# A change to a kernel

A Trainium2 kernel in raw Bass. Each change is traced through the code before it is run; then its result is given, and at the end why.

## The inputs

From the reference program:

~~~python
D_MODEL = 1024
BATCH = 1
SEQ = 256
DEPTH = 2
N_MEM = 256
DN_HEADS = 4
DN_DK = 128
DN_DV = 128
DN_CONV = 4
DN_CHUNK = 64
SWA_HEADS = 8
SWA_KV_HEADS = 2
SWA_DH = 64
WINDOW = 128
XA_HEADS = 4
XA_DH = 128
D_FF = 2816
N_BRANCH = 3
BRANCH_W = 512
DEEPNORM_ALPHA = (2 * DEPTH) ** 0.25
DEEPNORM_BETA = (8 * DEPTH) ** -0.25
LN_EPS = 1e-5
RMS_EPS = 1e-6
NEG_INF = -1e30
IN_SPLITS = (DN_HEADS * DN_DK, DN_HEADS * DN_DK, DN_HEADS * DN_DV, DN_HEADS, DN_HEADS,
             DN_HEADS * DN_DV, SWA_HEADS * SWA_DH, SWA_KV_HEADS * SWA_DH, SWA_KV_HEADS * SWA_DH,
             XA_HEADS * XA_DH, N_BRANCH * D_MODEL)
D_IN = sum(IN_SPLITS)
VALUE_SEGMENTS = (2, 8)
GROUP_WIDTH = D_MODEL // 4
N_GROUPS = 5
MIX_WIDTH = N_GROUPS * GROUP_WIDTH
POOL_WINDOWS = (2, 4, 8, 16)
POOL_CH = GROUP_WIDTH // len(POOL_WINDOWS)
CONV_WIDTH = 31
SHORT_CONV_WIDTH = 3
DIFF_HEADS = 4
DIFF_HEAD_DIM = GROUP_WIDTH // (2 * DIFF_HEADS)
MEM_HEADS = 4
Q_BLOCK = 128
PEER_HEADS = 8
def setup_inputs(seed=0):
    out = dict(first_inputs(seed))
    for name, value in second_inputs(seed + 1).items():
        if name != "x":
            out[name + "_2"] = value
    return out
def setup_inputs(seed=0):
    import zlib
    import numpy as np
    out = dict(_drawn_inputs(seed))
    spreads = {}
    factors = {'mem': 4.434,
     'mem_ln_g': 8.0,
     'mem_ln_b': 8.0,
     'dn_a_log': 2.8,
     'dn_norm_w': 8.0,
     'swa_sinks': 8.0,
     'w_mem_kv': 3.291,
     'conv_ln_g_2': 5.393,
     'conv_ln_b_2': 5.619,
     'diff_qk_norm_2': 5.92,
     'diff_subln_2': 6.026,
     'mem_norm_2': 4.252,
     'mem_qk_norm_2': 4.002,
     'group_norm_2': 2.775,
     'norm_ffn_2': 7.8}
    for name, (base, spread) in spreads.items():
        noise = np.random.default_rng([zlib.crc32(name.encode()), seed]).standard_normal(out[name].shape)
        drawn = base * np.exp(spread * noise) if base else spread * noise
        out[name] = __import__('jax').numpy.asarray(drawn.astype(out[name].dtype))
    for name, factor in factors.items():
        out[name] = (out[name] * factor).astype(out[name].dtype)
    return out
~~~

## The kernel

This version passes the check below. Parts that the changes do not touch are left out, as marked.

~~~python
import math
from contextlib import ExitStack
import numpy as np
import concourse.bass as bass
from concourse import mybir
F32 = mybir.dt.float32
U32 = mybir.dt.uint32
ALU = mybir.AluOpType
ACT = mybir.ActivationFunctionType
AX = mybir.AxisListType
P = 128
D = 1024
KC = D // P
T = 256
TT = T // P
DEPTH = 2
F = 2816
FC = F // P
HEADS = 4
CHUNK = 64
SW_HEADS = 8
SW_DH = 64
ALPHA = (2 * DEPTH) ** 0.25
# ... lines 24 to 26 left out
BLOCKS = 16
SLAB = BLOCKS * P
RING = 3
BANKS = 3
GU_SLABS = FC
DOWN_SLABS = KC * FC // BLOCKS
# ... lines 33 to 38 left out
OUT_SLABS = 4
FFN1_AT = 0
MEM_AT = FFN1_AT + GU_SLABS + DOWN_SLABS
WIN_AT = MEM_AT + MEM_SLABS
BR_AT = WIN_AT + WIN_SLABS
OUT_AT = BR_AT + BR_SLABS
FFN2_AT = OUT_AT + OUT_SLABS
MEM_STATS_AT, GB_AT = 4, 12
SLABS = FFN2_AT + GU_SLABS + DOWN_SLABS
# ... lines 48 to 53 stand in the diff
CONST_AT = {name: P * i for i, name in enumerate(CONSTS)}
CHUNK_COL = P * len(CONSTS)
CONST_COLS = CHUNK_COL + 2
LN_G, LN_B = 0, 3 * KC
# ... lines 58 to 63 left out
PRM_COLS = SINKS + SW_HEADS
class Signal:
    def __init__(self, sem, per_layer, before=0):
        self.sem, self.per_layer, self.before = sem, per_layer, before
    def at(self, layer, n):
        return layer * self.per_layer + (self.before + n)
class Steps:
    def __init__(self, eng, sem):
        self.eng, self.sem, self.n = eng, sem, 0
    def did(self, instruction):
        instruction.then_inc(self.sem, 1)
        self.n += 1
    def join(self):
        self.eng.wait_ge(self.sem, self.n)
def signals_of(nc, stack, prefix=""):
    def sem(name):
        return stack.enter_context(nc.semaphore(prefix + name))
    def sig(name, per_layer, before=0):
        return Signal(sem(name), per_layer, before)
    def in_turn(name, *counts):
        one, at, all_ = sem(name), 0, sum(counts)
# ... lines 85 to 90 left out
def first_block(nc, stack, bank, x_tok, x_in, x_rows, stream, wba, params, mem_rows, mem_ln, ln_rows, consts):
    sem, sig, in_turn = signals_of(nc, stack)
    with ExitStack() as ctx:
        def sb(name, *shape):
            return ctx.enter_context(nc.sbuf_tensor(name, [P, *shape], F32))
        stat = bank[7]
        x = sb("x", KC, T)
        ring = sb("ring", RING, BLOCKS, P)
        hid = sb("hid", 24 * T)
        arena = sb("arena", 24 * T)
# ... lines 101 to 103 left out
        prm_all = sb("prm", DEPTH, PRM_COLS)
        wba_all = sb("wba_sb", DEPTH, KC * 2 * HEADS)
        memln = sb("memln", 2 * KC)
# ... lines 107 to 110 left out
        mem_n = sb("mem_n", KC, T)
        hidden = hid[:, 0:FC * T].rearrange("p (j t) -> p j t", t=T)
# ... lines 113 to 120 left out
        kT = sb("kT", HEADS, T)
        qT = sb("qT", HEADS, T)
        z = sb("z", HEADS, T)
        xaq = sb("xaq", HEADS, T)
        swq = sb("swq", HEADS, T)
# ... lines 126 to 132 left out
        dec = sb("dec", TT, HEADS, P)
        at_ = sb("at_", TT, HEADS, P)
        lt = sb("lt", TT, HEADS, P)
        X = sb("X", TT, HEADS, P)
        Y = sb("Y", TT, HEADS, P)
        Q = sb("Q", TT, HEADS, P)
        qkT = sb("qkT", TT, HEADS, P)
        kbe = sb("kbe", TT, HEADS, P)
        gb = ktail[:, :, :, :, :].rearrange("p a j h c -> p (a j h c)").rearrange("p (r d) -> p r d", d=D)
        vb = sb("vb", TT, HEADS, P)
        qdec = sb("qdec", TT, HEADS, P)
        o_dn = kT
        o_xa = sb("o_xa", HEADS, T)
        silu_sb = o_sw
        sm = sb("sm", 8, 16)
        vT = Q[:, :, :, :].rearrange("p a h c -> p (a h c)").rearrange("p (h t) -> p h t", t=T)
        gU = X
        bdiag = Y
        u_sb = dec
        wT = X
        v_new = Q[:, 0]
# ... lines 154 to 159 stand in the diff
        mem_loaded = sem("mem_loaded")
        gb_loaded = sig("gb_loaded", 48)
        slab_loaded = [sig(f"slab_loaded{k}", 16 * (SLABS // RING)) for k in range(RING)]
# ... lines 163 to 169 stand in the diff
        z_dve = sig("z_dve", 6, 2)
        z_act = sig("z_act", 6)
        zT_done = sig("zT_done", 6, 2)
        x_dve = sig("x_dve", 6, 2)
        x_act = sig("x_act", 6, 2)
        x_tok_ready = sig("x_tok_ready", 6)
# ... lines 176 to 217 left out
        def sync(sp, during_last):
# ... lines 219 to 223 left out
            sp.dma_start(x[:, :, :], x_in).then_inc(x_loaded, 16)
            for n in range(RING):
                fetch(n)
            sp.dma_start(y, mem_rows).then_inc(mem_loaded, 16)
            sp.dma_start(memln[:, :], mem_ln).then_inc(mem_loaded, 16)
            sp.dma_start(cst[:, :], consts).then_inc(in_loaded, 16)
            sp.dma_start(prm_all[:, :, :], params).then_inc(in_loaded, 16)
            sp.dma_start(wba_all[:, :, :], wba).then_inc(in_loaded, 16)
            sp.dma_start(x_tok[:, :, :], x_rows).then_inc(in_loaded, 16)
            for n in range(RING, DEPTH * SLABS):
                fetch(n)
                early = n - ((DEPTH - 1) * SLABS + FFN2_AT + 6)
                if 0 <= early < EARLY_LOADS:
                    if early == 0:
                        sp.wait_ge(slab_done.sem, slab_done.at(DEPTH - 1, FFN2_AT))
                    during_last(sp, early)
        def tensor(pe, during_last):
            mm = nc.tensor.matmul
            def slab(l, s):
                pe.wait_ge(slab_loaded[s % RING].sem, slab_loaded[s % RING].at(l, 16 * (s // RING + 1)))
                return ring[:, s % RING]
# ... lines 245 to 250 left out
            def x_waits(l, n, tt):
                pe.wait_ge(x_dve.sem, x_dve.at(l, 2 * n + tt + 1))
# ... lines 253 to 259 stand in the diff
                for c in range(KC):
                    last = nc.tensor.transpose(bank[b + c // 4][:, (c % 4) * P:(c % 4) * P + P],
                                               src[:, tt, c * P:c * P + P], c_("ident"))
                last.then_inc(zT_done.sem, 1)
            def by_rows(l, n, lhs, chunks, at, ready):
                slabs = chunks // 2
                def part(w, r, tt, half):
                    k = 2 * w + r
                    return mm(bank[3 + 2 * tt + half][:, :], lhs[:, k, tt * P:tt * P + P],
                              rows(w)[:, r * D + half * HALF:r * D + half * HALF + HALF],
                              start=(k == 0), stop=(k == chunks - 1))
# ... lines 271 to 280 left out
                tail = range(slabs - LAST, slabs)
                for w in tail:
                    slab(l, at + w)
                    for half in range(2):
# ... lines 285 to 287 left out
                        if w == tail[-1]:
                            last.then_inc(acc_done.sem, 1)
# ... lines 290 to 293 left out
                for w in tail[1:]:
                    for r in range(2):
                        last = part(w, r, 1, 0)
                last.then_inc(acc_done.sem, 1)
                if l < DEPTH - 1 or n < 2:
                    to_channels(l, n, 0, y)
                for w in tail[1:]:
# ... lines 301 to 311 stand in the diff
                        n = 2 * f - 1
                        for tt in range(TT):
                            if tt == 1:
                                to_channels(l, n, 1, y)
                            x_waits(l, n, tt)
                            for half in range(2):
                                for k in range(KC):
# ... lines 319 to 344 stand in the diff
                    for kk in range(4):
                        k = 4 * s + kk
                        for mt in range(TT):
                            last = mm(bank[2 if mt == 0 else 0][:, :], mem_n[:, k, mt * P:mt * P + P],
# ... lines 349 to 351 left out
                x_waits(l, 0, 1)
                pe.wait_ge(in_loaded, IN_ALL)
# ... lines 354 to 359 left out
                def project(w):
                    weights = slab(l, WIN_AT + w)
# ... lines 362 to 366 left out
                    if w != 12:
                        two_tiles(out, weights, x).then_inc(slab_done.sem, 1)
# ... lines 369 to 424 left out
                def gate_half(i):
# ... lines 426 to 430 left out
                    weights = ring[:, (WIN_AT + w) % RING]
# ... lines 432 to 630 left out
                for r in range(3 * KC):
# ... lines 632 to 634 left out
                    if r % 2 == 0 and use >= BANKS:
                        pe.wait_ge(mg_read.sem, mg_read.at(l, 2 * (use - BANKS) + 2))
                    for k in range(4):
                        last = mm(bank[use % BANKS][:, (r % 2) * T:(r % 2) * T + T], w4[:, 4 * (r % 4) + k, :],
                                  branch[r % 3][:, k, :], start=(k == 0), stop=(k == 3))
                    if r % 4 == 3:
                        last.then_inc(slab_done.sem, 1)
# ... lines 642 to 648 stand in the diff
                step.did(fn(eps[:, 2:3], eps[:, 0:1], ACT.Sqrt))
                step.join()
            def root(l, n, tt):
                act.wait_ge(ln_var.sem, ln_var.at(l, 2 * n + tt + 1))
                fn(sd[:, tt, 0:1], mv[:, tt, 1:2], ACT.Sqrt, bias=eps[:, 0:1]).then_inc(ln_std.sem, 1)
            def scaled(l, n, tt):
                root(l, n, tt)
# ... lines 656 to 665 stand in the diff
                act.wait_ge(in_loaded, IN_ALL)
# ... lines 667 to 685 stand in the diff
                root_table()
# ... lines 687 to 702 stand in the diff
                act.wait_ge(ba_done.sem, ba_done.at(l, 1))
                ba = stat[:, 0:4 * HEADS].rearrange("p (t n) -> p t n", t=TT)
# ... lines 705 to 718 left out
                def silu_tile(t):
                    act.wait_ge(conv_done.sem, conv_done.at(l, t + 1))
                    fn((kT, qT, vT)[t // 4][:, t % 4, :], conv[:, t % 2, :], ACT.Silu).then_inc(silu_done.sem, 1)
# ... lines 722 to 844 left out
                for h in range(SW_HEADS):
                    for qt in range(TT):
                        a, b = (0, P) if qt == 0 else (P, 3 * P)
                        n = SW_HEADS * qt + h
                        part = prob[:, h * 3 * P + a:h * 3 * P + b]
# ... lines 850 to 875 left out
                gate_sigmoid(7)
# ... lines 877 to 888 stand in the diff
                part = slice(half * HALF, half * HALF + HALF)
                step.join()
                v_stats = v.bn_stats(parts_bn[:, tt, half, :], y[:, tt, part])
                step.did(v_stats)
            def sums(l, n, tt):
                step.join()
                v.bn_aggr(mv[:, tt, :], parts_bn[:, tt, :, :]).then_inc(ln_var.sem, 1)
            def residual(l, n, tt, half, end):
                if l == 0 and n == 0:
                    dve.wait_ge(in_loaded, IN_ALL)
# ... lines 899 to 905 stand in the diff
                step.did(v.scalar_tensor_tensor(y[:, tt, part], x_tok[:, tt, part], ALPHA, bank[3 + 2 * tt + half][:, :],
                                                ALU.mult, ALU.add))
                half_sums(tt, half)
            def over_root(l, n, tt):
                dve.wait_ge(ln_std.sem, ln_std.at(l, 2 * n + tt + 1))
                step.did(v.reciprocal(sd[:, tt, 1:2], sd[:, tt, 0:1]))
                step.join()
            def scaled(l, n, tt, width):
                v.tensor_scalar(y[:, tt, 0:width], y[:, tt, 0:width], mv[:, tt, 0:1], sd[:, tt, 1:2], ALU.subtract,
                                ALU.mult).then_inc(z_dve.sem, 1)
            def scale_tile(l, n, tt):
                sums(l, n, tt)
                over_root(l, n, tt)
# ... lines 919 to 931 stand in the diff
                residual(l, n, 0, 0, end)
                residual(l, n, 0, 1, end)
                scale_tile(l, n, 0)
                if l == DEPTH - 1 and n == 2:
# ... lines 936 to 946 stand in the diff
                dve.wait_ge(gb_loaded.sem, gb_loaded.at(DEPTH - 1, 48))
                dve.wait_ge(z_dve.sem, z_dve.at(DEPTH - 1, 4 + tt + 1))
                row = x_tok[:, tt, 0:HALF]
                step.did(v.tensor_tensor(row, y[:, tt, 0:HALF], gb[:, 0, 0:HALF], ALU.mult))
                step.join()
                v.tensor_tensor(row, row, gb[:, 1, 0:HALF], ALU.add).then_inc(rows_by_dve, 1)
            def ffn(l, f, at):
                for j in range(GU_SLABS):
# ... lines 955 to 974 stand in the diff
            step.did(v.memset(vz[:, :, :, :], 0.0))
            step.did(v.memset(eps[:, 0:1], LN_EPS))
            step.did(v.memset(eps[:, 1:2], RMS_EPS))
            step.join()
# ... lines 979 to 986 stand in the diff
                                prm[:, DT_BIAS:DT_BIAS + HEADS].unsqueeze(1).broadcast_to([P, TT, HEADS]),
                                ALU.add).then_inc(a_shifted.sem, 1)
                dve.wait_ge(a_exp.sem, a_exp.at(l, 1))
                v.tensor_scalar(tiny[:, 3, :], tiny[:, 2, :], 1.0, None, ALU.add).then_inc(a_plus1.sem, 1)
# ... lines 991 to 1024 left out
                for t in range(3 * HEADS):
# ... lines 1026 to 1029 left out
                    src, acc = pad[:, w % 3, t % 2, :], conv[:, t % 2, :]
# ... lines 1031 to 1191 left out
                s3 = prob[:, 0:SW_HEADS * 3 * P].rearrange("p (h k) -> p h k", k=3 * P)
# ... lines 1193 to 1221 left out
                for r in range(3 * KC):
# ... lines 1223 to 1226 left out
                    dst = merged[:, j, :] if n == 0 else conv[:, j % 2, :]
                    v.tensor_tensor(dst, gates[:, r, :], half, ALU.mult).then_inc(mg_read.sem, 1)
                    if n > 0:
                        dve.wait_ge(mg_read.sem, mg_read.at(l, r + 1))
                        last = v.tensor_tensor(merged[:, j, :], merged[:, j, :], conv[:, j % 2, :], ALU.add)
                        if n == 1:
                            step.did(last)
                            step.join()
# ... lines 1235 to 1243 stand in the diff
                for n in range(3):
                    pool.wait_ge(gb_loaded.sem, gb_loaded.at(l, 16 * (n + 1)))
                    for tt in range(TT):
# ... lines 1247 to 1249 left out
                        part = slice(HALF if final else 0, D)
# ... lines 1251 to 1253 left out
                        g.tensor_tensor(row, row, gb[:, 1, part], ALU.add).then_inc(rows_by_pool if final else x_tok_ready.sem, 1)
# ... lines 1255 to 1270 left out
OUT_ORDER = (G_POOL, G_DIFF, G_MEM, G_SHORT, G_CONV)
# ... lines 1272 to 1321 left out
def second_block(nc, stack, bank, x_tok, stream, params, mem_rows, consts, keys, ffn_rows, peer_uv, out, rows_by_dve, rows_by_pool,
                 first_ident):
    sem, sig, in_turn = signals_of(nc, stack, "b_")
    with ExitStack() as ctx:
        def sb(name, *shape, dt=F32):
            return ctx.enter_context(nc.sbuf_tensor(name, [P, *shape], dt))
        stat = bank[7]
        edged = GT * (POOL_EDGE + T + POOL_EDGE)
        arena = sb("arena2", 68 * T + 3 * edged)
# ... lines 1331 to 1354 left out
        ring = sb("ring2", RING2, BLOCKS, P)
# ... lines 1356 to 1398 left out
        mem_loaded = sem("mem_loaded")
        in_loaded = sem("in_loaded")
# ... lines 1401 to 1407 left out
        slab_loaded = [sem(f"slab_loaded{k}") for k in range(RING2)]
        slab_done = sig("slab_done", SLABS2, RING2)
# ... lines 1410 to 1510 left out
            def slab(l, s):
                n = l * SLABS2 + s
                pe.wait_ge(slab_loaded[n % RING2], 16 * (n // RING2 + 1))
                return ring[:, n % RING2]
            def to_channels(l, n, tt):
                b = t_banks(l, n, tt)
                if n == 0:
                    pe.wait_ge(xz_dve.sem, xz_dve.at(l, tt + 1))
                    pe.wait_ge(xz_act.sem, xz_act.at(l, tt + 1))
                else:
                    pe.wait_ge(tok_ready.sem, tok_ready.at(l, tt + 1))
                for c in range(KC):
                    last = tr(bank[b[c // 4]][:, (c % 4) * P:(c % 4) * P + P], tok[:, tt, c * P:c * P + P], c_("ident"))
                last.then_inc(t_done.sem, 1)
# ... lines 1525 to 1690 left out
                def part(s, r, tt, half):
                    w = ring[:, (l * SLABS2 + S_OUT + s) % RING2].rearrange("p b n -> p (b n)")
                    return mm(bank[OUT_BANK[tt][half]][:, :], cat[:, 2 * OUT_ORDER[s] + r, tt * P:tt * P + P],
                              w[:, r * D + half * HALF:r * D + half * HALF + HALF],
                              start=(s == 0 and r == 0), stop=(s == N_GROUPS - 1 and r == 1))
# ... lines 1696 to 1852 left out
            def root_table():
                step.did(fn(eps[:, 2:3], eps[:, 0:1], ACT.Sqrt))
                step.join()
            def over_root(l, tt):
                act.wait_ge(r_ready.sem, r_ready.at(l, tt + 1))
                fn(tok[:, tt, HALF:D], x_tok[:, tt, HALF:D], ACT.Copy, scale=ss[:, tt, 2:3]).then_inc(xz_act.sem, 1)
            def by_channel(l, n, tt):
                act.wait_ge(t_done.sem, t_done.at(l, 2 * n + tt + 1))
                b = t_banks(l, n, tt)[1]
                if n == 0:
                    for c in range(4, KC):
                        last = fn(xn[:, c, tt * P:tt * P + P], bank[b][:, (c - 4) * P:(c - 4) * P + P], ACT.Copy,
                                  scale=prm[:, M_NORM + c:M_NORM + c + 1])
                else:
                    last = fn(xn[:, 4:8, tt * P:tt * P + P], bank[b][:, :].rearrange("p (c t) -> p c t", c=4), ACT.Copy)
                last.then_inc(xn_act.sem, 1)
# ... lines 1869 to 2058 left out
            def over_root(l, n, tt):
                dve.wait_ge(rms_std.sem, rms_std.at(l, 2 * n + tt + 1))
                v.reciprocal(ss[:, tt, 2:3], ss[:, tt, 1:2]).then_inc(r_ready.sem, 1)
                dve.wait_ge(r_ready.sem, r_ready.at(l, 2 * n + tt + 1))
                if n == 0:
                    v.tensor_scalar(tok[:, tt, 0:HALF], x_tok[:, tt, 0:HALF], ss[:, tt, 2:3], None, ALU.mult).then_inc(xz_dve.sem, 1)
                else:
                    stt(tok[:, tt, :], x_tok[:, tt, :], ss[:, tt, 2:3], gffn, ALU.mult, ALU.mult).then_inc(tok_ready.sem, 1)
# ... lines 2067 to 2302 left out
                def product(n):
                    tt, k, slot = n // TOPK % TT, n % TOPK, n % SLOTS
                    loaded = row_loaded[slot]
                    dve.wait_ge(loaded.sem, loaded.at(l, 16 * (n // SLOTS + 1)))
                    u = row_slot(n)[:, 0:D]
                    v.tensor_tensor_reduce(u, u, tok[:, tt, :], 1.0, 0.0, ALU.mult, ALU.add,
                                           dots[:, tt, k:k + 1]).then_inc(u_used.sem, 1)
# ... lines 2310 to 2400 left out
        for at, name in ((FFN1_AT, "ffn1"), (FFN2_AT, "ffn2")):
# ... lines 2402 to 2461 left out
        at = {S_POOL: 0, S_CONV: 256, S_GATE: 512, S_DQ: 768, S_DK: 1024, S_H: 1536, S_BG: 1792, S_CG: 2048, S_UM: 2304}
# ... lines 2463 to 2476 left out
        for at, name in ((M_NORM, "norm_mix_2"), (M_MEM, "mem_norm_2"), (M_PSCALE, "pool_scale_2"),
                         (M_CG, "conv_ln_g_2"), (M_CB, "conv_ln_b_2"), (M_GROUP, "group_norm_2")):
            cols = by_partition(a[name][l])
            o[:, at:at + cols.shape[1]] = cols
        for at, name, taps in ((M_DW, "conv_dw_2", TAPS), (M_SW, "sconv_w_2", S_TAPS)):
            o[:, at:at + GT * taps] = np.asarray(a[name][l]).reshape(taps, GT, P).transpose(2, 1, 0).reshape(P, GT * taps)
        for at, g in ((M_DQ, a["diff_qk_norm_2"][l][0]), (M_DK, a["diff_qk_norm_2"][l][1]), (M_SUB, a["diff_subln_2"][l]),
                      (M_MQ, a["mem_qk_norm_2"][l][0]), (M_MK, a["mem_qk_norm_2"][l][1])):
# ... lines 2485 to 2503 left out
        half = [np.minimum(t + w // 2, T) - np.maximum(t - w // 2, 0) for w in (2 << (2 * i), 4 << (2 * i))]
# ... lines 2505 to 2518 left out
        bank = [ctx.enter_context(nc.psum_tensor(f"bank{i}", [P, 512], F32)) for i in range(8)]
        x_tok = ctx.enter_context(nc.sbuf_tensor("x_tok", [P, TT, D], F32))
# ... lines 2521 to 2526 left out
        act_step, dve_step, pool_step = (ctx.enter_context(nc.semaphore(n)) for n in ("act_step", "dve_step", "pool_step"))
# ... lines 2528 to 2562 left out
~~~

## The check

Each version is built for the chip and then run in the instruction-level simulator with its race detector on. The run must end, and the outputs must be finite and agree with the reference within bounds. A version can fail by a data race, a semaphore race, a deadlock, NaN or inf, wrong values, a read of memory that it has not written, or a refusal by the build. The simulator fills memory that was never written with NaN and refuses most reads of bytes that still belong to an earlier tile.

## Change 1, to the kernel above

~~~diff
--- before.py
+++ after.py
@@ -48,6 +48,13 @@
 assert SLABS % RING == 0
 LAST = 3
 HALF = 512
+W_SLABS = GU_SLABS + DOWN_SLABS
+W_X, W_Y = (0, 1, 7), (6, 5, 2)
+W_ACC = {1: 0, 2: 1, 6: 3, 3: 4, 5: 6, 7: 5, 4: 2}
+LN_BANK = 3
+ACC_AT = (0, 6, 9)
+def seven_products(l, f):
+    return l < DEPTH - 1 or f == 0
 LEVELS = (1, 2, 4, 8, 16, 32)
 CONSTS = ["ident", "ones", "mean_dv", "cum", "same_chunk", "chunk0", "chunk1", "decay_bias"]
 CONSTS += [f"level{b}" for b in LEVELS] + ["sw_first", "sw_prev", "sw_own"]
@@ -154,6 +161,23 @@
         states = (Q[:, 1], sb("state_odd", HEADS, P))
         def c_(name, n=P):
             return cst[:, CONST_AT[name]:CONST_AT[name] + n]
+        def by_tile(t):
+            return t[:, :, :, :].rearrange("p a h c -> p (a h c)")
+        def by_head(t):
+            return t[:, :, :].rearrange("p h t -> p (h t)")
+        t_space = ((by_tile(dec), by_tile(at_)), (by_tile(lt), by_tile(X)), (by_head(z), by_head(o_xa)))
+        x_space = (by_tile(Y), by_tile(Q))
+        h_space = (by_tile(qkT), by_tile(kbe), by_tile(vb), by_tile(qdec), by_head(xaq), by_head(swq))
+        r_space = (by_head(kT), by_head(qT))
+        p1_sum, u2_sum, u3_sum = (arena[:, n * T:n * T + HALF] for n in (16, 18, 20))
+        def weight_sum(i, q):
+            return t_space[i % 3][(q - 1) // 2][:, (q - 1) % 2 * HALF:(q - 1) % 2 * HALF + HALF]
+        def x_sum(q):
+            return x_space[(q - 1) // 2][:, (q - 1) % 2 * HALF:(q - 1) % 2 * HALF + HALF].rearrange("p (k t) -> p k t", t=P)
+        def hidden_sums(pair, q):
+            return h_space[pair // 2].rearrange("p (a q t) -> p a q t", a=2, q=4)[:, :, q - 1, :]
+        def outputs_of(j):
+            return r_space[j % 2].rearrange("p (b t) -> p b t", t=P)
         in_loaded = sem("in_loaded")
         IN_ALL = 64
         x_loaded = sem("x_loaded")
@@ -163,7 +187,12 @@
         slab_done = sig("slab_done", SLABS, RING)
         silu_ready = sig("silu_ready", 2 * FC)
         hid_ready = sig("hid_ready", 2 * FC, BANKS)
-        acc_done = sig("acc_done", 9)
+        p1_copied = sig("p1_copied", 2 * (FC + 1))
+        gu_summed = sig("gu_summed", 2 * FC)
+        t_ready = sig("t_ready", 2 * W_SLABS)
+        xs_ready = sig("xs_ready", 8)
+        hs_ready = sig("hs_ready", 12)
+        acc_done = sig("acc_done", 15)
         ln_var = sig("ln_var", 6, 2)
         ln_std = sig("ln_std", 6, 2)
         ln_shift = sig("ln_shift", 6)
@@ -253,7 +282,7 @@
                 pe.wait_ge(x_act.sem, x_act.at(l, 2 * n + tt + 1))
             def to_channels(l, n, tt, src):
                 of_memory = l == 0 and n < 0
-                b = (3 if of_memory else 1) + 2 * tt
+                b = LN_BANK
                 pe.wait_ge(z_dve.sem, z_dve.at(l, 2 * n + tt + 1))
                 if not of_memory:
                     pe.wait_ge(z_act.sem, z_act.at(l, 2 * n + tt + 1))
@@ -301,11 +330,119 @@
                     for r in range(2):
                         last = part(w, r, 1, 1)
                     last.then_inc(slab_done.sem, 1)
+            def ffn_by_seven(l, f, at):
+                n, first = 2 * f - 1, l == 0 and f == 0
+                def free(j):
+                    if j >= BANKS:
+                        pe.wait_ge(gu_summed.sem, gu_summed.at(l, f * FC + j - BANKS + 1))
+                def first_tile(j):
+                    w, out = slab(l, at + j), bank[W_X[j % BANKS]]
+                    free(j)
+                    for at_k, lo in ((0, 0), (KC // 2, P)):
+                        for k in range(KC // 2):
+                            mm(out[:, lo:lo + P], w[:, at_k + k, :], x[:, at_k + k, 0:P], start=(k == 0), stop=(k == KC // 2 - 1))
+                def both_tiles(j):
+                    w, out_x, out_y = ring[:, (at + j) % RING], bank[W_X[j % BANKS]], bank[W_Y[j % BANKS]]
+                    free(j)
+                    pe.wait_ge(t_ready.sem, t_ready.at(l, f * W_SLABS + j + 1))
+                    def t_of(q):
+                        return weight_sum(j, q).rearrange("p (k n) -> p k n", n=P)
+                    def product(out, weights, rhs):
+                        for k in range(KC // 2):
+                            last = mm(out, weights[:, k, :], rhs[:, k, :], start=(k == 0), stop=(k == KC // 2 - 1))
+                        return last
+                    def sum_ready(m):
+                        if j == 0:
+                            pe.wait_ge(xs_ready.sem, xs_ready.at(l, 4 * f + m))
+                    product(out_y[:, 3 * P:4 * P], t_of(4), x[:, KC // 2:KC, P:T])
+                    sum_ready(1)
+                    product(out_y[:, P:2 * P], t_of(3), x_sum(3))
+                    sum_ready(2)
+                    product(out_y[:, 0:P], t_of(1), x_sum(1))
+                    sum_ready(3)
+                    product(out_x[:, 2 * P:3 * P], t_of(2), x_sum(2))
+                    sum_ready(4)
+                    product(out_y[:, 2 * P:3 * P], w[:, 3 * KC // 2:2 * KC, :], x_sum(4)).then_inc(slab_done.sem, 1)
+                if not first:
+                    x_waits(l, n, 0)
+                first_tile(0)
+                first_tile(1)
+                if not first:
+                    to_channels(l, n, 1, y)
+                first_tile(2)
+                if not first:
+                    x_waits(l, n, 1)
+                for j in range(GU_SLABS):
+                    if j >= BANKS:
+                        first_tile(j)
+                    both_tiles(j)
+                    if first and j == GU_SLABS // 2:
+                        pe.wait_ge(in_loaded, IN_ALL)
+                        to_channels(0, -1, 0, y)
+                    if first and j == GU_SLABS // 2 + 1:
+                        x_waits(0, -1, 0)
+                        to_channels(0, -1, 1, y)
+                if first:
+                    x_waits(0, -1, 1)
+                def product(w, i):
+                    pair = ring[:, (at + GU_SLABS + w) % RING].rearrange("p b n -> p (b n)")
+                    lo, hi = hidden[:, 2 * w, :], hidden[:, 2 * w + 1, :]
+                    if i == 1:
+                        lhs, rhs = lo[:, 0:P], pair[:, 0:HALF]
+                    elif i == 2:
+                        lhs, rhs = hi[:, 0:P], pair[:, D:D + HALF]
+                    elif i == 3:
+                        lhs, rhs = hidden_sums(w, 4)[:, w % 2, :], pair[:, D + HALF:2 * D]
+                    elif i == 4:
+                        lhs, rhs = hi[:, P:T], weight_sum(GU_SLABS + w, 4)
+                    else:
+                        q = {5: 1, 6: 2, 7: 3}[i]
+                        lhs, rhs = hidden_sums(w, q)[:, w % 2, :], weight_sum(GU_SLABS + w, q)
+                    return mm(bank[W_ACC[i]][:, :], lhs, rhs, start=(w == 0), stop=(w == DOWN_SLABS - 1))
+                def down_ready(w):
+                    slab(l, at + GU_SLABS + w)
+                    pe.wait_ge(hs_ready.sem, hs_ready.at(l, 6 * f + w // 2 + 1))
+                    pe.wait_ge(t_ready.sem, t_ready.at(l, f * W_SLABS + GU_SLABS + w + 1))
+                pe.wait_ge(gu_summed.sem, gu_summed.at(l, f * FC + GU_SLABS - 1))
+                for w in range(DOWN_SLABS - LAST):
+                    down_ready(w)
+                    product(w, 6)
+                    product(w, 3)
+                    product(w, 2)
+                    product(w, 7)
+                    product(w, 4)
+                    if w == 0:
+                        pe.wait_ge(gu_summed.sem, gu_summed.at(l, f * FC + GU_SLABS))
+                    product(w, 1)
+                    product(w, 5).then_inc(slab_done.sem, 1)
+                tail = range(DOWN_SLABS - LAST, DOWN_SLABS)
+                for w in tail:
+                    down_ready(w)
+                    last = product(w, 1)
+                last.then_inc(acc_done.sem, 1)
+                for w in tail:
+                    last = product(w, 6)
+                last.then_inc(acc_done.sem, 1)
+                for w in tail:
+                    last = product(w, 2)
+                last.then_inc(acc_done.sem, 1)
+                for w in tail:
+                    last = product(w, 5)
+                last.then_inc(acc_done.sem, 1)
+                for w in tail:
+                    last = product(w, 3)
+                last.then_inc(acc_done.sem, 1)
+                for w in tail:
+                    last = product(w, 7)
+                    if w == tail[-1]:
+                        last.then_inc(acc_done.sem, 1)
+                    product(w, 4).then_inc(slab_done.sem, 1)
+                to_channels(l, 2 * f, 0, y)
             def ffn(l, f, at):
                 for j in range(GU_SLABS):
                     w = slab(l, at + j)
                     out = bank[j % BANKS]
-                    if j > 0 or (l == 0 and f == 0):
+                    if j > 0:
                         pe.wait_ge(hid_ready.sem, hid_ready.at(l, f * FC + j - BANKS + 1))
                         two_tiles(out, w, x).then_inc(slab_done.sem, 1)
                     else:
@@ -319,26 +456,19 @@
                                     last = mm(out[:, half * T + tt * P:half * T + tt * P + P], w[:, half * KC + k, :],
                                               x[:, k, tt * P:tt * P + P], start=(k == 0), stop=(k == KC - 1))
                         last.then_inc(slab_done.sem, 1)
-                    if l == 0 and f == 0 and j == GU_SLABS // 2:
-                        pe.wait_ge(in_loaded, IN_ALL)
-                        to_channels(0, -1, 0, y)
-                        to_channels(0, -1, 1, y)
-                    if l == DEPTH - 1 and f == 1:
-                        during_last(pe, j)
+                    during_last(pe, j)
                 def ready(k):
                     pe.wait_ge(hid_ready.sem, hid_ready.at(l, f * FC + k + 1))
-                if l == 0 and f == 0:
-                    x_waits(0, -1, 1)
                 by_rows(l, 2 * f, hidden, FC, at + GU_SLABS, ready)
             pe.wait_ge(x_loaded, 16)
             for l in range(DEPTH):
-                ffn(l, 0, FFN1_AT)
+                ffn_by_seven(l, 0, FFN1_AT)
                 for s in range(2):
                     w = slab(l, MEM_AT + s)
                     two_tiles(bank[s], w, mem_n).then_inc(slab_done.sem, 1)
                     if s == 0:
+                        x_waits(l, 0, 0)
                         to_channels(l, 0, 1, y)
-                        x_waits(l, 0, 0)
                 pe.wait_ge(mem_evac.sem, mem_evac.at(l, 1))
                 for s in range(2):
                     w = slab(l, MEM_AT + 2 + s)
@@ -642,7 +772,10 @@
                 def merged_ready(k):
                     pe.wait_ge(mg_ready.sem, mg_ready.at(l, k + 1))
                 by_rows(l, 1, merged, KC, OUT_AT, merged_ready)
-                ffn(l, 1, FFN2_AT)
+                if seven_products(l, 1):
+                    ffn_by_seven(l, 1, FFN2_AT)
+                else:
+                    ffn(l, 1, FFN2_AT)
         def scalar(act, step, during_last):
             fn = nc.scalar.activation
             def root_table():
@@ -656,10 +789,10 @@
                 act.wait_ge(ln_shift.sem, ln_shift.at(l, 2 * n + tt + 1))
                 fn(y[:, tt, HALF:D], y[:, tt, HALF:D], ACT.Identity, bias=sd[:, tt, 2:3],
                    scale=sd[:, tt, 1:2]).then_inc(z_act.sem, 1)
-            def by_channel(l, n, tt, b, dst, gain, shift):
+            def by_channel(l, n, tt, dst, gain, shift):
                 act.wait_ge(zT_done.sem, zT_done.at(l, 2 * n + tt + 1))
                 for c in range(KC // 2, KC):
-                    last = fn(dst[:, c, tt * P:tt * P + P], bank[b + 1][:, (c % 4) * P:(c % 4) * P + P], ACT.Identity,
+                    last = fn(dst[:, c, tt * P:tt * P + P], bank[LN_BANK + 1][:, (c % 4) * P:(c % 4) * P + P], ACT.Identity,
                               bias=shift[:, c:c + 1], scale=gain[:, c:c + 1])
                 last.then_inc(x_act.sem, 1)
             def norm_params(l, n):
@@ -667,19 +800,30 @@
                 return (prm_all[:, l, LN_G + n * KC:LN_G + n * KC + KC], prm_all[:, l, LN_B + n * KC:LN_B + n * KC + KC])
             def rows_of_gain(l, n):
                 act.dma_start(gb, ln_rows[3 * l + n]).then_inc(gb_loaded.sem, 16)
+            def ffn_by_seven(l, f, at):
+                for j in range(GU_SLABS):
+                    act.wait_ge(slab_done.sem, slab_done.at(l, at + j + 1))
+                    fn(outputs_of(j)[:, 7, :], bank[W_X[j % BANKS]][:, 0:P], ACT.Copy).then_inc(p1_copied.sem, 1)
+                    act.wait_ge(gu_summed.sem, gu_summed.at(l, f * FC + j + 1))
+                    fn(silu_sb[:, j % BANKS, :].rearrange("p (a t) -> p a t", a=TT), outputs_of(j)[:, 0:4:2, :],
+                       ACT.Silu).then_inc(silu_ready.sem, 1)
+                    if l == 0 and f == 0 and j == MEM_STATS_AT:
+                        for tt in range(TT):
+                            root(0, -1, tt)
+                    if l == 0 and f == 0 and 0 <= j - GU_SLABS // 2 < TT:
+                        act.wait_ge(mem_loaded, 32)
+                        by_channel(0, -1, j - GU_SLABS // 2, mem_n, memln[:, 0:KC], memln[:, KC:2 * KC])
+                    if j == GB_AT:
+                        act.wait_ge(x_tok_ready.sem, x_tok_ready.at(l, 4 * f))
+                        rows_of_gain(l, 2 * f)
+                act.wait_ge(acc_done.sem, acc_done.at(l, ACC_AT[2 * f] + 1))
+                fn(p1_sum, bank[W_ACC[1]][:, :], ACT.Copy).then_inc(p1_copied.sem, 1)
+                root_table()
             def ffn(l, f, at):
                 for j in range(GU_SLABS):
                     act.wait_ge(slab_done.sem, slab_done.at(l, at + j + 1))
                     fn(silu_sb[:, j % BANKS, :], bank[j % BANKS][:, 0:T], ACT.Silu).then_inc(silu_ready.sem, 1)
-                    if l == 0 and f == 0 and j == MEM_STATS_AT:
-                        for tt in range(TT):
-                            root(0, -1, tt)
-                    if l == 0 and f == 0 and j == GU_SLABS // 2:
-                        act.wait_ge(mem_loaded, 32)
-                        for tt in range(TT):
-                            by_channel(0, -1, tt, 3 + 2 * tt, mem_n, memln[:, 0:KC], memln[:, KC:2 * KC])
-                    if l == DEPTH - 1 and f == 1:
-                        during_last(act, j)
+                    during_last(act, j)
                     if j == GB_AT:
                         act.wait_ge(x_tok_ready.sem, x_tok_ready.at(l, 4 * f))
                         rows_of_gain(l, 2 * f)
@@ -687,16 +831,16 @@
             act.wait_ge(zeroed, 1)
             for l in range(DEPTH):
                 prm = prm_all[:, l]
-                ffn(l, 0, FFN1_AT)
+                ffn_by_seven(l, 0, FFN1_AT)
                 scaled(l, 0, 0)
-                by_channel(l, 0, 0, 1, x, *norm_params(l, 0))
+                by_channel(l, 0, 0, x, *norm_params(l, 0))
                 scaled(l, 0, 1)
                 for s in range(2):
                     act.wait_ge(slab_done.sem, slab_done.at(l, MEM_AT + s + 1))
                     fn(kmem[:, 2 * s:2 * s + 2, :].rearrange("p h t -> p (h t)"), bank[s][:, :],
                        ACT.Copy).then_inc(mem_evac.sem, 1)
                     if s == 0:
-                        by_channel(l, 0, 1, 3, x, *norm_params(l, 0))
+                        by_channel(l, 0, 1, x, *norm_params(l, 0))
                 act.wait_ge(slab_done.sem, slab_done.at(l, MEM_AT + 4))
                 for mt in range(TT):
                     fn(vmem[:, mt, :], bank[2 if mt == 0 else 0][:, :], ACT.Copy).then_inc(mem_evac.sem, 1)
@@ -877,12 +1021,15 @@
                 root_table()
                 for tt in range(TT):
                     scaled(l, 1, tt)
-                    by_channel(l, 1, tt, 1 + 2 * tt, x, *norm_params(l, 1))
-                ffn(l, 1, FFN2_AT)
+                    by_channel(l, 1, tt, x, *norm_params(l, 1))
+                if seven_products(l, 1):
+                    ffn_by_seven(l, 1, FFN2_AT)
+                else:
+                    ffn(l, 1, FFN2_AT)
                 for tt in range(TT):
                     scaled(l, 2, tt)
                     if l < DEPTH - 1:
-                        by_channel(l, 2, tt, 1 + 2 * tt, x, *norm_params(l, 2))
+                        by_channel(l, 2, tt, x, *norm_params(l, 2))
         def vector(dve, step, during_last):
             v = nc.vector
             def half_sums(tt, half):
@@ -899,7 +1046,7 @@
                 else:
                     dve.wait_ge(x_tok_ready.sem, x_tok_ready.at(l, 2 * n + tt - 1))
                 if tt + half < 2:
-                    dve.wait_ge(acc_done.sem, acc_done.at(l, 3 * n + 2 * tt + half + 1))
+                    dve.wait_ge(acc_done.sem, acc_done.at(l, ACC_AT[n] + 2 * tt + half + 1))
                 else:
                     dve.wait_ge(slab_done.sem, slab_done.at(l, end))
                 part = slice(half * HALF, half * HALF + HALF)
@@ -919,13 +1066,133 @@
                 v.scalar_tensor_tensor(sd[:, tt, 2:3], mv[:, tt, 0:1], -1.0, sd[:, tt, 1:2], ALU.mult,
                                        ALU.mult).then_inc(ln_shift.sem, 1)
                 scaled(l, n, tt, HALF)
-            def by_channel(l, n, tt, b, dst, gain, shift):
+            def by_channel(l, n, tt, dst, gain, shift):
                 dve.wait_ge(zT_done.sem, zT_done.at(l, 2 * n + tt + 1))
                 for c in range(KC // 2):
-                    last = v.tensor_scalar(dst[:, c, tt * P:tt * P + P], bank[b][:, c * P:c * P + P], gain[:, c:c + 1],
+                    last = v.tensor_scalar(dst[:, c, tt * P:tt * P + P], bank[LN_BANK][:, c * P:c * P + P], gain[:, c:c + 1],
                                            shift[:, c:c + 1], ALU.mult, ALU.add)
                 last.then_inc(x_dve.sem, 1)
-            def norm(l, n, end):
+            def weight_sums(l, f, at, i):
+                slab = at + i
+                loaded = slab_loaded[slab % RING]
+                dve.wait_ge(loaded.sem, loaded.at(l, 16 * (slab // RING + 1)))
+                if i >= 3:
+                    dve.wait_ge(slab_done.sem, slab_done.at(l, slab - 2))
+                w = ring[:, slab % RING].rearrange("p b n -> p (b n)")
+                b11, b_1, b_2, b22 = (w[:, n * HALF:n * HALF + HALF] for n in range(4))
+                b12, b21 = (b_2, b_1) if i < GU_SLABS else (b_1, b_2)
+                t1, t2, t3, t4 = (weight_sum(i, q) for q in range(1, 5))
+                step.did(v.tensor_tensor(t1, b12, b11, ALU.subtract))
+                step.did(v.tensor_tensor(t3, b22, b12, ALU.subtract))
+                dve.wait_ge(step.sem, step.n - 1)
+                step.did(v.tensor_tensor(t2, b22, t1, ALU.subtract))
+                step.join()
+                v.tensor_tensor(t4, b21, t2, ALU.subtract).then_inc(t_ready.sem, 1)
+            def x_sums(l, f):
+                n = 2 * f - 1
+                if l == 0 and f == 0:
+                    dve.wait_ge(x_loaded, 16)
+                else:
+                    for tt in range(TT):
+                        dve.wait_ge(x_dve.sem, x_dve.at(l, 2 * n + tt + 1))
+                        dve.wait_ge(x_act.sem, x_act.at(l, 2 * n + tt + 1))
+                a11, a12 = x[:, 0:KC // 2, 0:P], x[:, KC // 2:KC, 0:P]
+                a21, a22 = x[:, 0:KC // 2, P:T], x[:, KC // 2:KC, P:T]
+                v.tensor_tensor(x_sum(3), a11, a21, ALU.subtract).then_inc(xs_ready.sem, 1)
+                v.tensor_tensor(x_sum(1), a21, a22, ALU.add).then_inc(xs_ready.sem, 1)
+                dve.wait_ge(xs_ready.sem, xs_ready.at(l, 4 * f + 2))
+                v.tensor_tensor(x_sum(2), x_sum(1), a11, ALU.subtract).then_inc(xs_ready.sem, 1)
+                dve.wait_ge(xs_ready.sem, xs_ready.at(l, 4 * f + 3))
+                v.tensor_tensor(x_sum(4), a12, x_sum(2), ALU.subtract).then_inc(xs_ready.sem, 1)
+            def pair_sums(l, f, g):
+                end = min(4 * g + 4, FC)
+                pairs = (end - 4 * g) // 2
+                dve.wait_ge(hid_ready.sem, hid_ready.at(l, f * FC + end))
+                a11, a12 = hidden[:, 4 * g:end:2, 0:P], hidden[:, 4 * g + 1:end:2, 0:P]
+                a21, a22 = hidden[:, 4 * g:end:2, P:T], hidden[:, 4 * g + 1:end:2, P:T]
+                s1, s2, s3, s4 = (hidden_sums(2 * g, q)[:, 0:pairs, :] for q in range(1, 5))
+                step.did(v.tensor_tensor(s1, a21, a22, ALU.add))
+                step.did(v.tensor_tensor(s3, a11, a21, ALU.subtract))
+                dve.wait_ge(step.sem, step.n - 1)
+                step.did(v.tensor_tensor(s2, s1, a11, ALU.subtract))
+                step.join()
+                v.tensor_tensor(s4, a12, s2, ALU.subtract).then_inc(hs_ready.sem, 1)
+            def ffn_by_seven(l, f, at):
+                if l == 0 and f == 0:
+                    weight_sums(l, f, at, 0)
+                x_sums(l, f)
+                weight_sums(l, f, at, 1)
+                for j in range(GU_SLABS):
+                    r, out_x, out_y = outputs_of(j), bank[W_X[j % BANKS]], bank[W_Y[j % BANKS]]
+                    def pairs(b):
+                        return b.rearrange("p (a t) -> p a t", a=2)
+                    dve.wait_ge(p1_copied.sem, p1_copied.at(l, f * (FC + 1) + j + 1))
+                    step.did(v.tensor_tensor(r[:, 0:8:4, :], r[:, 7, :].unsqueeze(1).broadcast_to([P, 2, P]),
+                                             pairs(out_x[:, P:3 * P]), ALU.add))
+                    step.join()
+                    step.did(v.tensor_tensor(r[:, 5:7, :], r[:, 4, :].unsqueeze(1).broadcast_to([P, 2, P]),
+                                             pairs(out_y[:, 0:2 * P]), ALU.add))
+                    step.join()
+                    step.did(v.tensor_tensor(r[:, 3, :], r[:, 6, :], out_y[:, 0:P], ALU.add))
+                    v.tensor_tensor(r[:, 1:3, :], r[:, 5:7, :], pairs(out_y[:, 2 * P:4 * P]), ALU.add).then_inc(gu_summed.sem, 1)
+                    weight_sums(l, f, at, j + 2)
+                    dve.wait_ge(silu_ready.sem, silu_ready.at(l, f * FC + j + 1))
+                    v.scalar_tensor_tensor(pairs(hidden[:, j, :]), pairs(silu_sb[:, j % BANKS, :]), 0.5, r[:, 1:4:2, :], ALU.mult,
+                                           ALU.mult).then_inc(hid_ready.sem, 1)
+                    if j % 4 == 3 or j == GU_SLABS - 1:
+                        pair_sums(l, f, j // 4)
+                    if l == 0 and f == 0:
+                        memory_norm(j)
+                for i in range(GU_SLABS + 2, W_SLABS):
+                    weight_sums(l, f, at, i)
+            def norm_by_seven(l, n, end, before_last=None):
+                dve.wait_ge(in_loaded, IN_ALL)
+                gain = prm_all[:, l, LN_G + n * KC:LN_G + n * KC + KC]
+                shift = prm_all[:, l, LN_B + n * KC:LN_B + n * KC + KC]
+                if not (l == 0 and n == 0):
+                    dve.wait_ge(x_tok_ready.sem, x_tok_ready.at(l, 2 * n))
+                def part(of, tt, half):
+                    return of[:, tt, half * HALF:half * HALF + HALF]
+                def done(m):
+                    dve.wait_ge(acc_done.sem, acc_done.at(l, ACC_AT[n] + m))
+                def from_x(tt, half, add):
+                    step.did(v.scalar_tensor_tensor(part(y, tt, half), part(x_tok, tt, half), ALPHA, add, ALU.mult, ALU.add))
+                def plus(tt, half, add):
+                    step.join()
+                    step.did(v.tensor_tensor(part(y, tt, half), part(y, tt, half), add, ALU.add))
+                def acc(i):
+                    return bank[W_ACC[i]][:, :]
+                done(1)
+                from_x(0, 0, acc(1))
+                done(2)
+                dve.wait_ge(p1_copied.sem, p1_copied.at(l, (n // 2 + 1) * (FC + 1)))
+                step.did(v.tensor_tensor(u2_sum, p1_sum, acc(6), ALU.add))
+                step.join()
+                from_x(0, 1, u2_sum)
+                done(3)
+                plus(0, 0, acc(2))
+                half_sums(0, 0)
+                done(4)
+                plus(0, 1, acc(5))
+                done(5)
+                plus(0, 1, acc(3))
+                half_sums(0, 1)
+                scale_tile(l, n, 0)
+                from_x(1, 1, acc(5))
+                done(6)
+                step.did(v.tensor_tensor(u3_sum, u2_sum, acc(7), ALU.add))
+                plus(1, 1, u3_sum)
+                half_sums(1, 1)
+                by_channel(l, n, 0, x, gain, shift)
+                dve.wait_ge(slab_done.sem, slab_done.at(l, end))
+                from_x(1, 0, acc(4))
+                plus(1, 0, u3_sum)
+                half_sums(1, 0)
+                scale_tile(l, n, 1)
+                if before_last is not None:
+                    before_last()
+                by_channel(l, n, 1, x, gain, shift)
+            def norm(l, n, end, before_last=None):
                 dve.wait_ge(in_loaded, IN_ALL)
                 gain = prm_all[:, l, LN_G + n * KC:LN_G + n * KC + KC]
                 shift = prm_all[:, l, LN_B + n * KC:LN_B + n * KC + KC]
@@ -936,11 +1203,13 @@
                     last_rows(0)
                 residual(l, n, 1, 0, end)
                 if l < DEPTH - 1 or n < 2:
-                    by_channel(l, n, 0, 1, x, gain, shift)
+                    by_channel(l, n, 0, x, gain, shift)
                 residual(l, n, 1, 1, end)
                 scale_tile(l, n, 1)
+                if before_last is not None:
+                    before_last()
                 if l < DEPTH - 1 or n < 2:
-                    by_channel(l, n, 1, 3, x, gain, shift)
+                    by_channel(l, n, 1, x, gain, shift)
                 else:
                     last_rows(1)
             def last_rows(tt):
@@ -955,20 +1224,19 @@
                     dve.wait_ge(silu_ready.sem, silu_ready.at(l, f * FC + j + 1))
                     v.scalar_tensor_tensor(hidden[:, j, :], silu_sb[:, j % BANKS, :], 0.5, bank[j % BANKS][:, T:2 * T], ALU.mult,
                                            ALU.mult).then_inc(hid_ready.sem, 1)
-                    if l == 0 and f == 0 and j == MEM_STATS_AT:
-                        dve.wait_ge(mem_loaded, 32)
-                        for tt in range(TT):
-                            for half in range(2):
-                                half_sums(tt, half)
-                            sums(0, -1, tt)
-                        for tt in range(TT):
-                            over_root(0, -1, tt)
-                            scaled(0, -1, tt, D)
-                    if l == 0 and f == 0 and j == GU_SLABS // 2:
-                        for tt in range(TT):
-                            by_channel(0, -1, tt, 3 + 2 * tt, mem_n, memln[:, 0:KC], memln[:, KC:2 * KC])
-                    if l == DEPTH - 1 and f == 1:
-                        during_last(dve, j)
+                    during_last(dve, j)
+            def memory_norm(j):
+                if j == MEM_STATS_AT:
+                    dve.wait_ge(mem_loaded, 32)
+                    for tt in range(TT):
+                        for half in range(2):
+                            half_sums(tt, half)
+                        sums(0, -1, tt)
+                    for tt in range(TT):
+                        over_root(0, -1, tt)
+                        scaled(0, -1, tt, D)
+                if 0 <= j - GU_SLABS // 2 < TT:
+                    by_channel(0, -1, j - GU_SLABS // 2, mem_n, memln[:, 0:KC], memln[:, KC:2 * KC])
             dve.sem_inc(hid_ready.sem, BANKS)
             step.did(v.memset(pad[:, :, :, 0:CONV_TAPS - 1], 0.0))
             step.did(v.memset(kz[:, :, :], 0.0))
@@ -979,8 +1247,8 @@
             dve.sem_inc(zeroed, 1)
             for l in range(DEPTH):
                 prm = prm_all[:, l]
-                ffn(l, 0, FFN1_AT)
-                norm(l, 0, MEM_AT)
+                ffn_by_seven(l, 0, FFN1_AT)
+                norm_by_seven(l, 0, MEM_AT)
                 dve.wait_ge(ba_done.sem, ba_done.at(l, 1))
                 ba = stat[:, 0:4 * HEADS].rearrange("p (t n) -> p t n", t=TT)
                 v.tensor_tensor(tiny[:, 1, :].rearrange("p (t n) -> p t n", t=TT), ba[:, :, HEADS:2 * HEADS],
@@ -1235,9 +1503,14 @@
                         else:
                             last.then_inc(mg_ready.sem, 1)
                             dve.wait_ge(mg_ready.sem, mg_ready.at(l, j + 1))
-                norm(l, 1, FFN2_AT)
-                ffn(l, 1, FFN2_AT)
-                norm(l, 2, SLABS)
+                if seven_products(l, 1):
+                    norm(l, 1, FFN2_AT, lambda: weight_sums(l, 1, FFN2_AT, 0))
+                    ffn_by_seven(l, 1, FFN2_AT)
+                    norm_by_seven(l, 2, SLABS, lambda: weight_sums(l + 1, 0, FFN1_AT, 0))
+                else:
+                    norm(l, 1, FFN2_AT)
+                    ffn(l, 1, FFN2_AT)
+                    norm(l, 2, SLABS)
         def gpsimd(pool, step):
             g = nc.gpsimd
             for l in range(DEPTH):
~~~

### Trace

1. Hunks in order.
- Constants: `W_SLABS` = 22+11 = 33, bank maps `W_X`, `W_Y`, `W_ACC`, `LN_BANK`, `ACC_AT`.
- Views: `t_space`, `x_space`, `h_space`, `r_space` over mixer buffers; three sums in `arena`.
- Semaphores: `p1_copied`, `gu_summed`, `t_ready`, `xs_ready`, `hs_ready`; `acc_done` goes to 15.
- PE: transposes move to banks 3 and 4; `ffn_by_seven` is added; `x_waits(l, 0, 0)` moves ahead of `to_channels(l, 0, 1, y)`.
- ACT: P1 copies, SiLU on sums, `by_channel` on bank 4.
- DVE: operand sums, output sums, `norm_by_seven`, `memory_norm`, `before_last`.

2. Is the seven-product algebra right for gate and up? A slab has gate k 0-3, gate k 4-7, up k 0-3, up k 4-7, hence b11, b21, b12, b22; `(b_2, b_1) if i < GU_SLABS` agrees. T1=b12-b11, T2=b22-T1, T3=b22-b12, T4=b21-T2; S1=a21+a22, S2=S1-a11, S3=a11-a21, S4=a12-S2. `first_tile` gives P1 and P2 in out_x columns 0 and P. `both_tiles` puts P6 in out_x 2P, and P5, P7, P3, P4 in out_y 0, P, 2P, 3P. The DVE forms r0=P1+P2, r4=P1+P6, r5=r4+P5, r6=r4+P7, r3=r6+P5, r1=r5+P3, r2=r6+P4. T4 carries the opposite sign to the textbook form, so adding P4 is right. r0 and r2 are the gates, r1 and r3 the ups, matching `0:4:2` and `1:4:2`.

3. Down projection: slab 22+w holds two rows of 1024, so b12 is `b_1` and b21 is `b_2`, as coded. Rows use P1+P2, P1+P6+P5+P3, U3+P5 and U3+P4 for (tile, half) = (0,0), (0,1), (1,1), (1,0); `norm_by_seven` adds exactly those. Values close.

4. Shapes: every space is 1024 columns. `r_space` gives 8x128; `hidden_sums` 2x4x128. Last group g=5: end=22, pairs=1, `hidden[:, 20:22:2]` has one row. Each added DVE sum has at most one PSUM tensor; `p1_sum` exists so that P1+P6 reads one from PSUM. The legality question closes.

5. Can a T slot be overwritten while PE reads it? i=0..2 fill slots 0..2; i=3 waits `slab_done.at(l, slab - 2)`, which counts slab i-3 as finished. At i=23 that is slab 20, slot 2. At i=32 it is slab 29. For i=0 of the next layer, `norm_by_seven` first waits `slab_done.at(l, end)`. Refill of the ring waits for PE, which waited `t_ready`, so DVE reads of the slab precede it.

6. Gate-up banks, j=0: X=0, Y=6; j=1: 1, 5; j=2: 7, 2; j=3 returns to 0, 6 after `gu_summed` reaches 1. That increment follows the DVE reads, and DVE had waited `p1_copied`, covering ACT's read. VectorE's queue is strict FIFO, and intermediate sums have `step.join()`. For r3 and r1, the hidden product comes after the joins in `weight_sums(j+2)` and after `silu_ready`, whose ACT instruction waited for `gu_summed`.

7. Several groups start in one bank. `first_mm` clears bits over the whole bank, as the Trainium skill's PSUM page states, but each four-product group ends before another starts, and cleared bits leave data intact. No partial sum is lost.

8. Down banks: P6=3, P3=4, P2=1, P7=5, P4=2, P1=0, P5=6. After `gu_summed` 21, j=19 (banks 1, 5) and j=20 (7, 2) are consumed; j=21 owns 0 and 6, and products 1 and 5 wait for 22. Banks 3 and 4 were released by x_waits. In the tail, acc_done order is P1, P6, P2, P5, P3, P7, matching done(1..6); P4 is covered by `slab_done`.

9. Does the tile-0 transpose overwrite a live accumulator? It writes banks 3 and 4 after `z_dve`; before that DVE read P6 into `u2_sum` and P3 in `plus(0, 1, acc(3))`. In `by_rows` tile 0 owned 3 and 4, both read before its scale. Tile-1 transposes into the same banks wait for both tile-0 readers: the moved `x_waits(l, 0, 0)`, the one before `first_tile(0)`, the tt=0 trip of `ffn`, or, for the memory norm, `x_waits(0, -1, 0)`. MEM then uses 0, 1, 2; bank 2's P4 was read before tile 1's z_dve.

10. Deadlock? DVE at j waits `p1_copied` j+1, ACT waits PE slab j, PE needs t_ready j+1, produced two trips earlier. `weight_sums(24)` waits slab 21, already able to finish; 25 waits down slab 0, which needs hs_ready 1 and t_ready 23, both posted. Memory norm: tile 0 transposes after j=11, its readers run in that trip, and tile 1 follows j=12. `before_last` at i=0 needs only a loaded slab, whose ring predecessor finishes independently. The waits progress.

11. Counts: p1_copied 23 per FFN, checked at 23 and 46; hs_ready 6 per FFN; acc_done 6+3+6=15. In the last layer n=2 gives only three, starting at 9, as `ACC_AT` says. `x_dve.at(1,-1)` = 6+2-1 = 7 equals layer 0's n=2 tile 0. Counts agree.

12. One open access: after acc_done's first tail increment, ACT runs `fn(p1_sum, bank[W_ACC[1]]...)` and DVE runs `from_x(0, 0, acc(1))`. Both read bank 0 and nothing orders them; `p1_copied` is awaited only afterwards. The PSUM page says silicon raises a collision even for reads against reads. No bytes are written here, so it is not a read-write race. The skill does not say whether the simulator checks two reads. The risk stays real.

13. New bytes in scratch: all seven-product sums are written before use. After the mixer, PE's acc_done orders reads of kT, o_xa and others ahead of DVE overwrites. The `arena` layout of `y` is in left-out lines, so columns 16T to 22T cannot be confirmed free.

14. Forecast: algebra, slots and waits close, and no certain fault appears. The riskiest new write, the single transpose pair in banks 3 and 4, is closed by `x_waits` before the tile-1 transposes. The remaining doubt is the shared read of bank 0, then unseen arena aliases. A pass is expected; otherwise a bank conflict would come first.

Verdict before the run: it passes the check (chance of passing: 70 in 100).

### Result

The version failed with a data race.

~~~text
PsumBankConflict: PSUM bank conflict (core 0): Activation READ(bank0) and the earlier DVE READ(bank0) both use PSUM bank 0, partitions 0-31, and nothing orders them: the earlier instruction is DVE instruction #294 and engine Activation is only synchronized with DVE instructions through #293.
Prior Instruction I-11922 : DVE TensorScalarPtr wait:S[acc_done]>=1 out=[dt.float32@arena_set:[[6144, 128], [1, 512]]] in=[dt.float32@x_tok_set:[[2048, 128], [1, 512]], 1.4142135623730951, dt.float32@bank0_set:[[512, 128], [1, 512]]] op0=AluOpType.mult reverse0=False op1=AluOpType.add reverse1=False apply_transpose=False is_tensor_scalar_addr=False is_scalar_tensor_tensor=True is_tensor_tensor_scan=False negate_second_output=False  update:S[dve_step]++1
Current Instruction I-9031 : ACT Activation wait:S[acc_done]>=1 out=[dt.float32@arena_set+4096:[[6144, 128], [1, 512]]] in=[dt.float32@bank0_set:[[512, 128], [1, 512]], 0, 1, 0] func=ActivationFunctionType.Copy  update:S[p1_copied]++1
~~~

## Trying a fix

Step 12 found this. The prior read is `from_x(0, 0, acc(1))` on DVE; the current one is the Activation copy into `p1_sum`. Both wait only for acc_done>=1 and read bank0. A repair can order them; the existing wait on `p1_copied`, moved ahead of `from_x`, does so.

~~~diff
--- before.py
+++ after.py
@@ -1164,7 +1164,7 @@
                     return bank[W_ACC[i]][:, :]
                 done(1)
+                dve.wait_ge(p1_copied.sem, p1_copied.at(l, (n // 2 + 1) * (FC + 1)))
                 from_x(0, 0, acc(1))
                 done(2)
-                dve.wait_ge(p1_copied.sem, p1_copied.at(l, (n // 2 + 1) * (FC + 1)))
                 step.did(v.tensor_tensor(u2_sum, p1_sum, acc(6), ALU.add))
                 step.join()
~~~

The DVE read of bank 0 now follows the Activation copy at both seven-product norms, with counts 23 and 46 unchanged. The copy needs only `acc_done` and earlier Activation work, so the moved wait closes no cycle. Later writes to bank 0 wait for `z_dve`, hence for both readers. No semaphore or memory is added. The copy and the sums at columns 16T to 22T of `arena` may still meet left-out aliases, and the run stopped before layer 1. Chance of passing: 72 in 100.

The patched version passed the check.

The pass confirms that the moved wait orders the two readers of bank 0, and no second fault showed; the patched version was not run on a chip. The patch cures the fault. It gives up the overlap of Activation's copy with `from_x`. "Both seven-product norms, with counts 23 and 46" is wrong: there are three such norms, and the one in layer 1 waits for 69.

## Why change 1 failed

The deciding rule is in the Trainium skill's page on PSUM: two engines may not access one bank and quadrant at once, reads against reads included. Before the change DVE alone read these accumulators, so no second reader had to be ordered. If the two reads overlap on a chip, that page reports `PSUM_COLLISION` with status 1004 and mostly wrong data in the colliding reads (this kernel on a chip: not run).

The trace in hindsight. Step 12 found the exact pair and said "nothing orders them", then left it as a risk because the simulator might not check two reads. The rule that it had just cited covers reads against reads, so an unordered pair that breaks it should have decided the forecast. Step 14 instead called it a remaining doubt and predicted a pass.

Step 12's "No bytes are written here, so it is not a read-write race" is true of bank 0 but beside the point, as collisions go by bank and quadrant, not by bytes changed.

Step 8 checked when PE may write the banks and in which order the accumulators are finished; it did not list the engines that read each one. Step 14's "algebra, slots and waits close" was false of the waits, and it named the transpose pair in banks 3 and 4 the riskiest new write although bank 0 was left open.

To carry over. When a change makes a second engine read a PSUM accumulator, look for a semaphore that orders the two readers, since two engines' reads of one bank and quadrant collide when they come at the same time; two waits on the same producer count release both at once and order neither.
